# A change to a kernel

A Trainium2 kernel in Tile. Each change is traced through the code before it is run; then its result is given, and at the end why.

## The inputs

From the reference program:

~~~python
D_MODEL = 1024
BATCH = 1
SEQ = 1024
DEPTH = 1
DEC_BATCH = 1
DEC_SEQ = 32
PAST_LEN = 512
CHUNK = 64
D_MIX = 2 * D_MODEL
D_A = D_MIX // 4
D_B = D_MIX // 2
D_C = D_MIX // 4
CONV_A_W = 3
SSM_HEAD_DIM = 64
SSM_HEADS = D_B // SSM_HEAD_DIM
SSM_GROUPS = 2
SSM_STATE = 128
CONV_B_W = 4
D_XBC = D_B + 2 * SSM_GROUPS * SSM_STATE
SSD_CHUNK = CHUNK
CONV_C_W = 31
D_FF = ((8 * D_MODEL // 3 + 127) // 128) * 128
CONV_F_W = 3
D_IN = 3 * D_A + D_B + D_XBC + SSM_HEADS + 2 * D_C
EPS = 1e-5
kernel_name = 'hybrid_stream_encoder_step'
_first_inputs = setup_inputs
_narrow_inputs = setup_inputs
~~~

The reference program's inputs, by name, type and shape:

~~~text
x_prompt: float32 [1, 1024, 1024]
x_sample: float32 [1, 32, 1024]
state_conv_a: float32 [1, 1, 2, 512]
state_ssm: float32 [1, 1, 16, 64, 128]
state_conv_b: float32 [1, 1, 3, 1536]
state_conv_c: float32 [1, 1, 30, 512]
state_conv_ffn: float32 [1, 1, 2, 2816]
norm_mix_g: float32 [1, 1024]
w_in: float32 [1, 1024, 5136]
conv_a_w: float32 [1, 3, 512]
conv_b_w: float32 [1, 4, 1536]
conv_b_bias: float32 [1, 1536]
dt_bias: float32 [1, 16]
a_log: float32 [1, 16]
d_skip: float32 [1, 16]
ssm_norm_g: float32 [1, 1024]
conv_c_w: float32 [1, 31, 512]
conv_c_bias: float32 [1, 512]
ln_c_g: float32 [1, 512]
ln_c_b: float32 [1, 512]
w_out: float32 [1, 2048, 1024]
norm_ffn_g: float32 [1, 1024]
w_up: float32 [1, 1024, 5632]
conv_ffn_w: float32 [1, 3, 2816]
w_down: float32 [1, 2816, 1024]
final_norm_g: float32 [1024]
~~~

## The kernel

This version passes the check below. Parts that the changes do not touch are left out, as marked.

~~~python
from collections import deque
from contextlib import ExitStack
import concourse.bass as bass
import concourse.tile as tile
from concourse import mybir
from concourse.masks import make_identity
F32 = mybir.dt.float32
F32R = mybir.dt.float32r
ALU = mybir.AluOpType
AF = mybir.ActivationFunctionType
PSUM = bass.MemoryType.PSUM
DRAM = bass.MemoryType.DRAM
P = 128
D = 1024
# ... lines 15 to 25 stand in the diff
        self.credit = 0.0
    def add(self, gen, front=False):
        (self.tasks.appendleft if front else self.tasks.append)(gen)
    def pump(self, amount):
        self.credit = min(self.credit + amount, amount + 1.0)
        while self.tasks and self.credit > 0:
# ... lines 32 to 37 stand in the diff
        for _ in gen:
            pass
        if gen in self.tasks:
            self.tasks.remove(gen)
    def drain(self):
        while self.tasks:
            if next(self.tasks[0], None) is None:
                self.tasks.popleft()
# ... lines 46 to 56 left out
):
    nc = tc.nc
    v, act, pe, pool = nc.vector, nc.scalar, nc.tensor, nc.gpsimd
    ctx = ExitStack()
    with ctx:
        const = ctx.enter_context(tc.tile_pool(name="const", bufs=1))
# ... lines 63 to 73 stand in the diff
        ones = const.tile([P, P], F32, name="ones")
        v.memset(ones, 1.0)
        tri = const.tile([P, P], F32, name="tri")
        pool.affine_select(out=tri, in_=ones, compare_op=ALU.is_ge, fill=0.0, base=0,
# ... lines 78 to 84 stand in the diff
            return w[0, r0:r0 + D, c:c + P].rearrange("(k p) m -> p k m", p=P)
        units = []
        for f in range(4):
            units.append(("c_gate", f, [cols(w_in, 0, COL_G + 512 + f * P)]))
# ... lines 89 to 94 left out
        XBC = [8, 10, 0, 1, 2, 3, 9, 11, 4, 5, 6, 7]
# ... lines 96 to 119 left out
        index = {(kind, i): n for n, (kind, i, _) in enumerate(units)}
        raw, parts = {}, {}
        def load(n):
            if n >= len(units) or n in raw or n in parts:
                return
            kind, i, srcs = units[n]
            r = slot(1024, name=f"raw{n}")
            if kind == "dt":
                dma(out=r[:, 0:128].rearrange("p (k m) -> p k m", m=16),
                    in_=w_in[0, :, COL_DT:COL_DT + 16].rearrange("(k p) m -> p k m", p=P))
            else:
                dst = r.rearrange("p (k m) -> p k m", m=P)
                step = 8 // len(srcs)
                for j, s in enumerate(srcs):
                    dma(out=dst[:, j * step:(j + 1) * step, :], in_=s)
            raw[n] = r
# ... lines 136 to 155 left out
        def weights(n, ahead=1):
# ... lines 157 to 164 left out
        bg = Background()
        deferred = []
        ticks = []
# ... lines 168 to 174 left out
        psum = ExitStack()
        gps = psum.enter_context(tc.tile_pool(name="gps", bufs=3, space=PSUM))
        ops = psum.enter_context(tc.tile_pool(name="ops", bufs=1, space=PSUM))
        def bank(tag):
# ... lines 179 to 201 stand in the diff
            else:
# ... lines 203 to 209 stand in the diff
        def gapped(buf, k, c0, w):
            return [(o, n, (2 * k + t if s else k + t)) for o, t, n, s in split_tokens(c0, w)]
        def run_pieces(k):
            return [(0, 0, NP), (NP, NP + k, NS)]
        def conv_steps(out, buf, k, w_of, bias=None):
            L = NP + k + NS
            if bias is None:
                v.tensor_scalar(out=out[:, 0:L], in0=buf[:, 0:L], scalar1=w_of(0), scalar2=None,
                                op0=ALU.mult)
            else:
                v.tensor_scalar(out=out[:, 0:L], in0=buf[:, 0:L], scalar1=w_of(0), scalar2=bias,
                                op0=ALU.mult, op1=ALU.add)
            yield 0.7
            for j in range(1, k + 1):
                v.scalar_tensor_tensor(out=out[:, 0:L], in0=buf[:, j:j + L], scalar=w_of(j),
                                       in1=out[:, 0:L], op0=ALU.mult, op1=ALU.add)
                yield 1.35
        def pcol(c):
            return par[:, c:c + 1]
        def token_rows(t):
            return (x_prompt[0, t * P:(t + 1) * P, :], P) if t < 8 else (x_sample[0], NS)
        xt = []
        def load_x(t):
            src, n = token_rows(t)
            x = slot(1024, name=f"x{t}")
# ... lines 235 to 242 stand in the diff
             ("b_c", conv_c_bias[0].rearrange("(f p) -> f p", p=P), 4)],
            [("st_c", state_conv_c[0, 0].rearrange("k (f p) -> (k f) p", p=P), 120),
             ("g_ln", ln_c_g[0].rearrange("(f p) -> f p", p=P), 4),
             ("b_ln", ln_c_b[0].rearrange("(f p) -> f p", p=P), 4)],
            [("w_b", conv_b_w[0].rearrange("k (f p) -> (k f) p", p=P), 48),
# ... lines 248 to 250 left out
             ("st_a", state_conv_a[0, 0].rearrange("k (f p) -> (k f) p", p=P), 8),
# ... lines 252 to 328 stand in the diff
            pool.tensor_copy(buf[:, k + NP:2 * k + NP], st)
        def take_state(pack, buf, k, f):
            pool.tensor_copy(pack[:, 0, :, f], buf[:, NP:NP + k])
            pool.tensor_copy(pack[:, 1, :, f], buf[:, NP + k + NS:NP + 2 * k + NS])
        def give_state(pack, k, F, outs, tag):
            for j, dst in enumerate(outs):
# ... lines 335 to 337 left out
                act.activation(s[0:k * F, 0:P], b[0:k * F, 0:P], AF.Copy)
                dma(out=dst[0, 0].rearrange("k (f p) -> (k f) p", p=P), in_=s[0:k * F, 0:P])
        scope = ExitStack()
# ... lines 341 to 365 stand in the diff
            vt = slot(T, name="vt")
# ... lines 367 to 370 left out
            def e_v(j, c0, w, ps, vt=vt):
                act.activation(vt[:, c0:c0 + w], ps[:, 0:w], AF.Copy)
            def e_c(j, c0, w, ps, vt=vt, buf=buf, uc=uc, f=f):
# ... lines 374 to 379 left out
            def e_b(j, c0, w, ps, uc=uc, ya=ya, f=f):
                for o, t, n, s in split_tokens(c0, w):
                    u = t + 2 if s else t
                    v.tensor_tensor(out=ya[:, t:t + n], in0=ps[:, o:o + n], in1=uc[:, u:u + n],
# ... lines 384 to 399 stand in the diff
        etot = const.tile([P, 144], F32, name="etot")
        acd = dram.tile([16, T], F32, name="acd")
        ecd = dram.tile([16, T], F32, name="ecd")
        def dt_steps():
            wk = slot(1024, name="dtwork")
# ... lines 405 to 416 stand in the diff
            v.tensor_tensor(out=x[0:NS, 128:144], in0=b[0:NS, 128:144], in1=dtb[0:NS, :], op=ALU.add)
            v.scalar_tensor_tensor(out=e, in0=x, scalar=-1.0, in1=x, op0=ALU.mult, op1=ALU.max)
            act.activation(e, e, AF.Exp, scale=-1.0)
            yield 1.0
# ... lines 421 to 435 left out
            v.tensor_copy(dtv[0:NS, 128:144], x[0:NS, 128:144])
            dap = slot(288, name="dap")
            d3 = dap.rearrange("p (t h) -> p t h", h=32)
            v.memset(dap, 0.0)
# ... lines 440 to 446 stand in the diff
            pe.matmul(bd[:, 1], ones, d3[:, :, 0:16], start=True, stop=True)
            v.tensor_scalar(out=nacum, in0=b[:, 0:144], scalar1=-1.0, scalar2=None, op0=ALU.mult)
# ... lines 449 to 455 stand in the diff
                b = bank(tag)
                ts = range(4 * j, min(4 * j + 4, 9))
                o = 0
                for t in ts:
# ... lines 460 to 467 left out
        dt_task = dt_steps()
        bg.add(dt_task, front=True)
        xbc = {}
# ... lines 471 to 480 left out
        b_tasks = {}
        def xbc_unit(i):
            buf = slot(T + 6, name=f"bb{i}")
            put_state(buf, 3, "st_b", i, 12)
# ... lines 485 to 491 stand in the diff
        yc = []
        def layer_norm():
            a = cacc
# ... lines 495 to 539 left out
        y2 = [(g, c) for g in range(2) for c in range(9)]
        ssd = {"phase": 0, "j": 0}
        live = {}
        spool = []
        def chunk_cols(c):
            return (c * P, P) if c < 8 else (NP, NS)
        def s_fetch(j):
            if j >= len(y2):
                return
            g, c = y2[j]
            c0, q = chunk_cols(c)
            e = slot(1024, name="E")
            e3 = e[:, 0:8 * q].rearrange("p (h q) -> p h q", q=q)
            dma(out=e3[0:q], in_=acd[8 * g:8 * g + 8, c0:c0 + q].partition_broadcast(q))
            pool.affine_select(out=e3[0:q], in_=e3[0:q], compare_op=ALU.is_ge, fill=-1e30, base=0,
# ... lines 555 to 561 stand in the diff
                        in_=src[half].partition_broadcast(64))
            live[j] = {"e": e3, "ea": ea}
        state = {}
        def s_a(j):
            g, c = y2[j]
            c0, q = chunk_cols(c)
            xT = bank("xT")
            mb = bank("misc")
            for i in range(4):
                pe.transpose(xT[0:q, i * P:(i + 1) * P], xbc[4 * g + i][:, c0:c0 + q], ident)
            pe.transpose(mb[0:q, 0:P], xbc[8 + g][:, c0:c0 + q], ident)
            pe.matmul(mb[0:q, P:P + q], xbc[8 + g][:, c0:c0 + q], xbc[10 + g][:, c0:c0 + q],
                      start=True, stop=True)
            live[j].update(xT=xT, mb=mb)
        def s_b(j):
            g, c = y2[j]
            c0, q = chunk_cols(c)
            d = live[j]
            h0 = 16 * c + 8 * g
            xd = spool[0].tile([P, 512], F32, tag="xd", bufs=2, name="xd")
            v.tensor_tensor(out=xd[0:q].rearrange("p (h e) -> p h e", e=64),
                            in0=d["xT"][0:q].rearrange("p (h e) -> p h e", e=64),
                            in1=dtv[0:q, h0:h0 + 8].unsqueeze(2).to_broadcast([q, 8, 64]), op=ALU.mult)
            bt = spool[0].tile([P, P], F32, tag="bt", bufs=2, name="bt")
            act.activation(bt[0:q, :], d["mb"][0:q, 0:P], AF.Copy)
            xe = spool[0].tile([P, 512], F32, tag="xe", bufs=2, name="xe")
            pool.tensor_tensor(out=xe[0:q].rearrange("p (h e) -> p h e", e=64),
# ... lines 589 to 598 stand in the diff
            d = live[j]
            v.tensor_tensor(out=d["e"][0:q], in0=d["e"][0:q],
                            in1=d["mb"][0:q, P:P + q].unsqueeze(1).to_broadcast([q, 8, q]), op=ALU.mult)
        def s_d(j):
            g, c = y2[j]
# ... lines 604 to 609 stand in the diff
                for i in range(4):
                    pe.matmul(yo[:, i * q:(i + 1) * q], S[:, i * P:(i + 1) * P], cm, start=True, stop=True)
                d["yo"] = yo
            yd = bank("yd")
            for h in range(8):
# ... lines 615 to 623 stand in the diff
            d = live.pop(j)
            h0 = 16 * c + 8 * g
            if c == 0:
                S = state[g, False] = spool[0].tile([P, 512], F32, tag="S", bufs=2, name="S")
                v.tensor_copy(S, d["st"])
# ... lines 629 to 634 left out
                v.tensor_tensor(out=S, in0=S, in1=d["st"], op=ALU.add)
# ... lines 636 to 639 left out
                v.tensor_tensor(out=y[:, 0:4 * q], in0=d["yo"][:, 0:4 * q], in1=d["ea"][:, 0:4 * q],
                                op=ALU.mult)
                v.tensor_tensor(out=y[:, 0:4 * q], in0=y[:, 0:4 * q], in1=d["yd"][:, 0:4 * q], op=ALU.add)
            for i in range(4):
                t = 4 * g + i
                o = xbc[t][:, c0:c0 + q]
                v.scalar_tensor_tensor(out=o, in0=o, scalar=dskip[:, t:t + 1], in1=y[:, i * q:(i + 1) * q],
                                       op0=ALU.mult, op1=ALU.add)
            if c >= 7:
                give_ssm(g, c == 8)
# ... lines 650 to 656 stand in the diff
                pe.transpose(b[:, i * P:(i + 1) * P], si[:, i, :], ident)
            S = state[g, True] = spool[0].tile([P, 512], F32, tag="S", bufs=2, name="S")
            v.tensor_copy(S, b)
        def give_ssm(g, sample):
            S = state.pop((g, sample))
# ... lines 662 to 713 stand in the diff
                q = slot(T, name="ysq") if ssb else slot(T, name="ssb")
                act.activation(q, xbc[t], AF.Square)
                if ssb:
                    v.tensor_tensor(out=ssb[0], in0=ssb[0], in1=q, op=ALU.add)
                    yield 1.3
                else:
                    ssb.append(q)
        def split_y(t):
# ... lines 722 to 757 stand in the diff
                s = small("zs")
                act.activation(s[:, 0:w], ps[:, 0:w], AF.Copy)
                def put():
                    dma(out=zd[t][:, c0:c0 + w], in_=s[:, 0:w])
# ... lines 762 to 771 stand in the diff
                y = yc[k - 4]
            else:
# ... lines 774 to 818 stand in the diff
            split_y(t)
        rb = slot(T, name="rb")
        for c0, w in CH:
            rms_factor(rb, ssb[0], c0, w, "misc")
        ssb.clear()
        rpool = scope.enter_context(tc.tile_pool(name="res", bufs=1))
        res, fH, fL = [], [], []
        ss2 = slot(T, name="ss2")
        yH = [gH[t] for t in range(8)]
        yL = [gL[t] for t in range(8)]
        gH.clear()
        gL.clear()
        for m in range(8):
# ... lines 832 to 837 left out
            def e_o2(j, c0, w, ps, m=m, r=r, a=a, b=b):
                s = small("o2")
                gk = pcol(at["gf"] + m)
# ... lines 841 to 844 left out
                v.scalar_tensor_tensor(out=b[:, c0:c0 + w], in0=rc, scalar=gk,
                                       in1=a[:, c0:c0 + w].bitcast(F32), op0=ALU.mult, op1=ALU.subtract)
                if m == 0:
                    act.activation(ss2[:, c0:c0 + w], rc, AF.Square)
                else:
# ... lines 850 to 856 stand in the diff
            rms_factor(rf, ss2, c0, w, "misc")
# ... lines 858 to 864 stand in the diff
        def up_group(fs):
            for f in fs:
# ... lines 867 to 875 left out
                        for _ in conv_steps(ca, buf, 2, lambda i: pcol(at["w_f"] + NF * i + f)):
# ... lines 877 to 881 left out
                def e_u(j, c0, w, ps):
                    for o, t, n, s in split_tokens(c0, w):
                        u = t + 2 if s else t
                        v.tensor_tensor(out=p[:, t:t + n], in0=ps[:, o:o + n], in1=ca[:, u:u + n],
# ... lines 886 to 892 stand in the diff
                mid[f] = (a, b)
        def down_group(fs, last=False):
            n0 = index["down", fs[0]]
            ws = [weights(n0 + i, 1) for i in range(len(fs))]
# ... lines 897 to 903 stand in the diff
                o = ps[:, 0:w]
                for i, ((hi, lo), (a, b)) in enumerate(zip(ws, ms)):
# ... lines 906 to 910 left out
                v.tensor_tensor(out=rc, in0=rc, in1=o, op=ALU.add)
                if last and m == 7:
                    final(j)
# ... lines 914 to 939 stand in the diff
            if g == len(GROUPS) - 1:
# ... lines 941 to 943 left out
        dma(out=gb, in_=final_norm_g.partition_broadcast(P))
        gbc.append(gb)
# ... lines 946 to 952 stand in the diff
        'norm_ffn_g', 'w_up', 'conv_ffn_w', 'w_down', 'final_norm_g']
_STATES = [(1, 1, 2, 512), (1, 1, 16, 64, 128), (1, 1, 3, 1536), (1, 1, 30, 512), (1, 1, 2, 2816)]
_OUTS = [(1, 1024, 1024), (1, 32, 1024)] + _STATES + _STATES
def kernel(**inputs):
# ... lines 957 to 961 left out
    for name in _INS:
        a = _np.ascontiguousarray(inputs[name])
        arrays[f"in_{name}_dram"] = a
# ... lines 965 to 971 stand in the diff
~~~

## The check

Each version is built for the chip and then run in the instruction-level simulator with its race detector on. The run must end, and the outputs must be finite and agree with the reference within bounds. A version can fail by a data race, a semaphore race, a deadlock, NaN or inf, wrong values, a read of memory that it has not written, or a refusal by the build. The simulator fills memory that was never written with NaN and refuses most reads of bytes that still belong to an earlier tile. Tile gives a tile its slot at its first write; tiles of one tag take their slots in the order in which the code first writes them, while other ready work may be reordered; a deadlock over slots is found when the kernel is built.

## Change 1, to the kernel above

~~~diff
--- before.py
+++ after.py
@@ -15,11 +15,13 @@
 NP = 1024
 NS = 32
 T = NP + NS
-CH = [(0, 384), (384, 384), (768, 288)]
+CH = [(0, 256), (256, 384), (640, 416)]
+TILES = [(0, 1), (2, 3, 4), (5, 6, 7, 8)]
 FF = 2816
 NF = FF // P
 EPS = 1e-5
 COL_V, COL_B, COL_C, COL_Z, COL_X, COL_DT, COL_G = 0, 512, 1024, 1536, 2560, 4096, 4112
+PAUSE = float('inf')
 class Background:
     def __init__(self):
         self.tasks = deque()
@@ -32,6 +34,8 @@
             cost = next(self.tasks[0], None)
             if cost is None:
                 self.tasks.popleft()
+            elif cost is PAUSE:
+                self.credit = 0.0
             else:
                 self.credit -= cost
     def finish(self, gen):
@@ -63,11 +67,12 @@
         dram = ctx.enter_context(tc.tile_pool(name="dram", bufs=1, space=DRAM))
         stage = ctx.enter_context(tc.tile_pool(name="stage", bufs=4))
         slots = ctx.enter_context(tc.tile_pool(name="slots", bufs=SLOTS))
-        ctx.enter_context(tc.manual_schedule())
+        if MANUAL:
+            ctx.enter_context(tc.manual_schedule())
         def slot(cols, dtype=F32, name="s"):
             return slots.tile([P, cols], dtype, tag="s", name=name)
         def small(name, bufs=4):
-            return stage.tile([P, 384], F32, tag="c", name=name)
+            return stage.tile([P, 416], F32, tag="c", name=name)
         dma = nc.sync.dma_start
         ident = const.tile([P, P], F32, name="ident")
         make_identity(nc, ident)
@@ -78,7 +83,7 @@
                            pattern=[[1, P]], channel_multiplier=-1)
         eps = const.tile([P, 1], F32, name="eps")
         v.memset(eps, EPS)
-        par = const.tile([P, 512], F32, name="par")
+        par = const.tile([P, 520], F32, name="par")
         sel = const.tile([P, 16], F32, name="sel")
         v.tensor_tensor(out=sel, in0=ident[:, 0:16], in1=ident[:, 32:48], op=ALU.add)
         def cols(w, r0, c):
@@ -179,23 +184,21 @@
             if tag == "g":
                 return gps.tile([P, 512], F32, tag="g", name="g")
             return ops.tile([P, 512], F32, tag=tag, name=tag)
-        def product(n, aH, aL, evac, amount, kouter=False, ahead=1):
+        def three(o, hi, lo, aH, aL, k, first, last, c0, w):
+            x, y = aH[k][:, c0:c0 + w], aL[k][:, c0:c0 + w]
+            pe.matmul(o, hi[:, k, :], x, start=first, stop=False)
+            if lo is None:
+                pe.matmul(o, hi[:, k, :], y, start=False, stop=last)
+                return
+            pe.matmul(o, hi[:, k, :], y, start=False, stop=False)
+            pe.matmul(o, lo[:, k, :], x, start=False, stop=last)
+        def product(n, aH, aL, evac, amount, kouter=False, ahead=1, K=tuple(range(8))):
             hi, lo = weights(n, ahead)
-            K = range(len(aH))
-            last = len(aH) - 1
-            def three(ps, k, c0, w):
-                o = ps[:, 0:w]
-                pe.matmul(o, hi[:, k, :], aH[k][:, c0:c0 + w], start=(k == 0), stop=False)
-                if lo is None:
-                    pe.matmul(o, hi[:, k, :], aL[k][:, c0:c0 + w], start=False, stop=(k == last))
-                    return
-                pe.matmul(o, hi[:, k, :], aL[k][:, c0:c0 + w], start=False, stop=False)
-                pe.matmul(o, lo[:, k, :], aH[k][:, c0:c0 + w], start=False, stop=(k == last))
             if kouter:
                 banks = [bank("g") for _ in CH]
                 for k in K:
                     for ps, (c0, w) in zip(banks, CH):
-                        three(ps, k, c0, w)
+                        three(ps[:, 0:w], hi, lo, aH, aL, k, k == K[0], k == K[-1], c0, w)
                 for j, (c0, w) in enumerate(CH):
                     evac(j, c0, w, banks[j])
                     tick(amount)
@@ -203,7 +206,7 @@
                 for j, (c0, w) in enumerate(CH):
                     ps = bank("g")
                     for k in K:
-                        three(ps, k, c0, w)
+                        three(ps[:, 0:w], hi, lo, aH, aL, k, k == K[0], k == K[-1], c0, w)
                     evac(j, c0, w, ps)
                     tick(amount)
             del parts[n]
@@ -235,8 +238,8 @@
             dma(out=x[0:n, :], in_=src)
             xt.append(x)
         ROWS = [
-            [("gm", norm_mix_g[0].rearrange("(f p) -> f p", p=P), 8),
-             ("w_f", conv_ffn_w[0].rearrange("k (f p) -> (k f) p", p=P), 66),
+            [("gm", norm_mix_g[0].rearrange("(f p) -> f p", p=P), 8)],
+            [("w_f", conv_ffn_w[0].rearrange("k (f p) -> (k f) p", p=P), 66),
              ("st_f", state_conv_ffn[0, 0].rearrange("k (f p) -> (k f) p", p=P), 44),
              ("gf", norm_ffn_g[0].rearrange("(f p) -> f p", p=P), 8)],
             [("w_c", conv_c_w[0].rearrange("k (f p) -> (k f) p", p=P), 124),
@@ -252,77 +255,99 @@
              ("g_s", ssm_norm_g[0].rearrange("(f p) -> f p", p=P), 8)],
         ]
         at = {}
-        rows_t = []
-        def load_rows(i):
+        rows_t = {}
+        def load_rows(i, start=dma):
             r = const.tile([P, P], F32, tag="rows", bufs=2, name=f"rows{i}")
             n = 0
+            base = 0 if i == 0 else P * i - 120
             for name, src, k in ROWS[i]:
-                dma(out=r[n:n + k, :], in_=src)
-                at[name] = P * i + n
+                start(out=r[n:n + k, :], in_=src)
+                at[name] = base + n
                 n += k
-            rows_t.append((r, n))
+            rows_t[i] = (r, n, base)
         def turn_rows(i):
-            r, n = rows_t[i]
+            r, n, base = rows_t[i]
             b = bank("misc")
             pe.transpose(b[:, 0:n], r[0:n, :], ident[0:n, 0:n])
-            v.tensor_copy(par[:, P * i:P * i + n], b[:, 0:n])
-        load_rows(0)
-        for t in range(3):
+            v.tensor_copy(par[:, base:base + n], b[:, 0:n])
+        for t in TILES[0]:
             load_x(t)
         load(0)
-        load_rows(1)
         load(1)
-        for t in range(3, 6):
+        for t in TILES[1]:
             load_x(t)
-        for t in range(6, 9):
+        load(2)
+        load(3)
+        for t in TILES[2]:
             load_x(t)
-        turn_rows(0)
-        turn_rows(1)
+        load_rows(0, nc.scalar.dma_start)
+        hH = [slot(T, F32R, name=f"hH{k}") for k in range(8)]
+        hL = [slot(T, F32R, name=f"hL{k}") for k in range(8)]
+        ssx = const.tile([P, 16], F32, name="ssx")
+        hxs = {}
+        def normalize(t, on_vector):
+            n = P if t < 8 else NS
+            h = hxs[t] = slot(1024, name=f"hx{t}")
+            r = ssx[0:n, t:t + 1]
+            x = xt[t][0:n, :]
+            if on_vector:
+                v.scalar_tensor_tensor(out=h[0:n, :], in0=x, scalar=1.0, in1=x, op0=ALU.mult,
+                                       op1=ALU.mult, accum_out=r)
+            else:
+                act.activation(h[0:n, :], x, AF.Square, accum_out=r)
+            act.activation(r, r, AF.Sqrt, scale=1.0 / D, bias=eps[0:n])
+            yield
+            v.reciprocal(out=r, in_=r)
+            v.tensor_scalar(out=h[0:n, :], in0=x, scalar1=r, scalar2=None, op0=ALU.mult)
+        def turn(j, k, tag):
+            c0, w = CH[j]
+            b = bank(tag)
+            o = 0
+            for t in TILES[j]:
+                n = P if t < 8 else NS
+                pe.transpose(b[:, o:o + n], hxs[t][0:n, k * P:(k + 1) * P], ident[0:n, 0:n])
+                o += n
+            gk = pcol(at["gm"] + k)
+            act.activation(hH[k][:, c0:c0 + w], b[:, 0:w], AF.Copy, scale=gk)
+            v.scalar_tensor_tensor(out=hL[k][:, c0:c0 + w], in0=b[:, 0:w], scalar=gk,
+                                   in1=hH[k][:, c0:c0 + w].bitcast(F32),
+                                   op0=ALU.mult, op1=ALU.subtract)
+        def prepare(j):
+            steps = [normalize(t, i % 2 == 1) for i, t in enumerate(TILES[j])]
+            for g in steps:
+                next(g)
+            yield
+            for g in steps:
+                next(g, None)
+            yield
+            for k in range(8):
+                turn(j, k, ("xT", "misc", "yo", "yd", "st")[k % 5])
+                if k in (3,):
+                    yield
+        with tc.manual_schedule():
+            act.activation(ssx[:, 15:16], eps, AF.Sqrt)
+            turn_rows(0)
+            steps = [normalize(t, t == 1) for t in TILES[0]]
+            for g in steps:
+                next(g)
+            for g in steps:
+                next(g, None)
+            for k in range(8):
+                turn(0, k, ("xT", "misc", "yo", "yd", "st", "xT", "misc", "yo")[k])
+                if k == 0:
+                    convert(0)
         dskip = const.tile([P, 8], F32, name="dskip")
         dtb = const.tile([P, 16], F32, name="dtb")
         ahd = const.tile([P, 16], F32, name="ahd")
-        hH = [slot(T, F32R, name=f"hH{k}") for k in range(8)]
-        hL = [slot(T, F32R, name=f"hL{k}") for k in range(8)]
-        ssx = const.tile([P, 16], F32, name="ssx")
-        banks_all = ["g", "xT", "g", "misc", "g", "yo", "yd", "st"]
-        for j, (c0, w) in enumerate(CH):
-            ts = range(3 * j, 3 * j + 3)
-            hx = []
-            for t in ts:
-                n = P if t < 8 else NS
-                h = slot(1024, name=f"hx{t}")
-                act.activation(h[0:n, :], xt[t][0:n, :], AF.Square, accum_out=ssx[0:n, t:t + 1])
-                act.activation(ssx[0:n, t:t + 1], ssx[0:n, t:t + 1], AF.Sqrt, scale=1.0 / D,
-                               bias=eps[0:n])
-                v.reciprocal(out=ssx[0:n, t:t + 1], in_=ssx[0:n, t:t + 1])
-                v.tensor_scalar(out=h[0:n, :], in0=xt[t][0:n, :], scalar1=ssx[0:n, t:t + 1],
-                                scalar2=None, op0=ALU.mult)
-                hx.append((h, n))
-            if j == 0:
-                convert(0)
-            for k in range(8):
-                b = bank(banks_all[k])
-                o = 0
-                for h, n in hx:
-                    pe.transpose(b[:, o:o + n], h[0:n, k * P:(k + 1) * P], ident[0:n, 0:n])
-                    o += n
-                gk = pcol(at["gm"] + k)
-                act.activation(hH[k][:, c0:c0 + w], b[:, 0:w], AF.Copy, scale=gk)
-                v.scalar_tensor_tensor(out=hL[k][:, c0:c0 + w], in0=b[:, 0:w], scalar=gk,
-                                       in1=hH[k][:, c0:c0 + w].bitcast(F32),
-                                       op0=ALU.mult, op1=ALU.subtract)
-            if j == 0:
-                convert(1)
-        del xt
-        load_rows(2)
-        load_rows(3)
-        turn_rows(2)
-        turn_rows(3)
-        for half in range(2):
-            dma(out=dskip[64 * half:64 * half + 64, :],
-                in_=d_skip[0].rearrange("(t h) -> h t", h=2)[half].partition_broadcast(64))
-        dma(out=dtb, in_=dt_bias[0].partition_broadcast(P))
-        dma(out=ahd, in_=a_log[0].partition_broadcast(P))
+        def load_vectors():
+            for i in (2, 3, 4, 1):
+                load_rows(i)
+                turn_rows(i)
+            for half in range(2):
+                dma(out=dskip[64 * half:64 * half + 64, :],
+                    in_=d_skip[0].rearrange("(t h) -> h t", h=2)[half].partition_broadcast(64))
+            dma(out=dtb, in_=dt_bias[0].partition_broadcast(P))
+            dma(out=ahd, in_=a_log[0].partition_broadcast(P))
         def put_state(buf, k, name, f, F):
             pool.memset(buf[:, 0:k], 0.0)
             st = par[:, at[name]:at[name] + k * F].rearrange("p (k f) -> p k f", f=F)[:, :, f]
@@ -341,25 +366,78 @@
         cpool = scope.enter_context(tc.tile_pool(name="cbuf", bufs=1))
         cpack = cpool.tile([P, 2, 30, 4], F32, name="cpack")
         cacc = []
+        c_tasks = []
         def conv_c(f, buf):
             a = slot(NP + 30 + NS, name=f"cacc{f}")
             cacc.append(a)
-            yield from conv_steps(a, buf, 30, lambda j: pcol(at["w_c"] + 4 * j + f),
-                                  pcol(at["b_c"] + f))
-        for f in range(4):
-            buf = cpool.tile([P, 60 + T], F32, name=f"cb{f}")
-            put_state(buf, 30, "st_c", f, 4)
-            sg = slot(T, name="sg")
-            def gate(j, c0, w, ps, sg=sg):
+            steps = conv_steps(a, buf, 30, lambda j: pcol(at["w_c"] + 4 * j + f), pcol(at["b_c"] + f))
+            while True:
+                with tc.high_priority(offset=PRIO[2]):
+                    c = next(steps, None)
+                if c is None:
+                    return
+                yield c
+        bufs = [cpool.tile([P, 60 + T], F32, name=f"cb{f}") for f in range(4)]
+        sgs = {}
+        def e_gate(f):
+            sgs[f] = sg = slot(T, name="sg")
+            def evac(j, c0, w, ps):
                 act.activation(sg[:, c0:c0 + w], ps[:, 0:w], AF.Sigmoid)
-            def val(j, c0, w, ps, sg=sg, buf=buf):
+            return evac
+        def e_val(f):
+            sg, buf = sgs.pop(f), bufs[f]
+            def evac(j, c0, w, ps):
                 for o, n, b in gapped(buf, 30, c0, w):
                     v.tensor_tensor(out=buf[:, b:b + n], in0=ps[:, o:o + n],
                                     in1=sg[:, c0 + o:c0 + o + n], op=ALU.mult)
-            product(index["c_gate", f], hH, hL, gate, 2.9)
-            product(index["c_val", f], hH, hL, val, 2.4)
-            take_state(cpack, buf, 30, f)
-            bg.add(conv_c(f, buf))
+            return evac
+        def after_val(f):
+            put_state(bufs[f], 30, "st_c", f, 4)
+            take_state(cpack, bufs[f], 30, f)
+            c_tasks.append(conv_c(f, bufs[f]))
+            bg.add(c_tasks[-1])
+        def first_products():
+            ns = [index["c_gate", 0], index["c_val", 0], index["c_gate", 1], index["c_val", 1]]
+            evacs = [e_gate(0), e_val(0), e_gate(1), e_val(1)]
+            for j, (c0, w) in enumerate(CH):
+                nxt = prepare(j + 1) if j < 2 else iter(())
+                for q in range(4):
+                    hi, lo = (convert(ns[q]), parts[ns[q]])[1]
+                    ps = bank("g")
+                    if j == 0 and q == 0:
+                        for k in range(8):
+                            for x in (hH, hL):
+                                pe.matmul(ps[:, 0:w], hi[:, k, :], x[k][:, c0:c0 + w],
+                                          start=(k == 0 and x is hH), stop=False)
+                        for k in range(8):
+                            pe.matmul(ps[:, 0:w], lo[:, k, :], hH[k][:, c0:c0 + w], start=False,
+                                      stop=(k == 7))
+                    else:
+                        for k in range(8):
+                            three(ps[:, 0:w], hi, lo, hH, hL, k, k == 0, k == 7, c0, w)
+                    evacs[q](j, c0, w, ps)
+                    if j == 0 and q < 3:
+                        convert(ns[q + 1])
+                    if j == 0 and q == 3:
+                        load_vectors()
+                    next(nxt, None)
+                for _ in nxt:
+                    pass
+                if j == 0:
+                    load(4)
+                if j == 1:
+                    load(5)
+                    convert(4)
+            for n in ns:
+                del parts[n]
+        first_products()
+        del xt
+        after_val(0)
+        after_val(1)
+        for f in (2, 3):
+            product(index["c_gate", f], hH, hL, e_gate(f), PUMP[0])
+            product(index["c_val", f], hH, hL, e_val(f), PUMP[1])
+            after_val(f)
         apack = const.tile([P, 2, 2, 4], F32, name="apack")
         yad = [dram.tile([P, T], F32, name=f"yad{f}") for f in range(4)]
         for f in range(4):
@@ -384,16 +462,16 @@
                                     op=ALU.mult)
                 if j == 2:
                     deferred.append(lambda: dma(out=yad[f], in_=ya))
-            product(index["a_v", f], hH, hL, e_v, 2.9)
-            product(index["a_c", f], hH, hL, e_c, 1.4)
+            product(index["a_v", f], hH, hL, e_v, PUMP[2])
+            product(index["a_c", f], hH, hL, e_c, PUMP[3])
             take_state(apack, buf, 2, f)
-            product(index["a_b", f], hH, hL, e_b, 2.3)
+            product(index["a_b", f], hH, hL, e_b, PUMP[4])
         give_state(cpack, 30, 4, (p_conv_c, s_conv_c), "yo")
         give_state(apack, 2, 4, (p_conv_a, s_conv_a), "yd")
         dts = slot(T, name="dts")
         def e_dt(j, c0, w, ps):
             act.activation(dts[:, c0:c0 + w], ps[:, 0:w], AF.Copy)
-        product(index["dt", 0], hH, hL, e_dt, 2.0)
+        product(index["dt", 0], hH, hL, e_dt, PUMP[5])
         dtv = const.tile([P, 144], F32, name="dtv")
         dend = const.tile([P, 144], F32, name="dend")
         nacum = const.tile([P, 144], F32, name="nacum")
@@ -405,12 +483,12 @@
             x, e, r, s, q, m = (wk[:, 144 * i:144 * i + 144] for i in range(6))
             b = bank("misc")
             v.memset(wk, 0.0)
-            act.activation(ahd, ahd, AF.Exp)
+            tc.keep_in_program_order(act.activation(ahd, ahd, AF.Exp))
             for t in range(9):
                 n = P if t < 8 else NS
                 pe.matmul(b[0:n, 16 * t:16 * t + 16], dts[:, t * P:t * P + n], sel,
                           start=True, stop=True)
-            yield 1.0
+            yield PAUSE
             v.tensor_tensor(out=x[:, 0:128].rearrange("p (t h) -> p t h", h=16),
                             in0=b[:, 0:128].rearrange("p (t h) -> p t h", h=16),
                             in1=dtb.unsqueeze(1).to_broadcast([P, 8, 16]), op=ALU.add)
@@ -440,7 +518,7 @@
             v.scalar_tensor_tensor(out=d3[:, :, 0:16], in0=dtv.rearrange("p (t h) -> p t h", h=16),
                                    scalar=-1.0, in1=ahd.unsqueeze(1).to_broadcast([P, 9, 16]),
                                    op0=ALU.mult, op1=ALU.mult)
-            yield 2.0
+            yield PAUSE
             b = bank("misc")
             bd = b[:, 0:288].rearrange("p (a t h) -> p a t h", a=2, h=16)
             pe.matmul(bd[:, 0], tri, d3[:, :, 0:16], start=True, stop=True)
@@ -449,7 +527,7 @@
             v.tensor_tensor(out=dend, in0=b[:, 144:288], in1=nacum, op=ALU.add)
             act.activation(etot, b[:, 144:288], AF.Exp)
             act.activation(dend, dend, AF.Exp)
-            yield 1.0
+            yield PAUSE
             ac = slot(T, name="ac")
             ec = slot(T, name="ec")
             for j, tag in enumerate(("yo", "yd", "st")):
@@ -485,7 +563,7 @@
             def evac(j, c0, w, ps):
                 for o, n, b in gapped(buf, 3, c0, w):
                     act.activation(buf[:, b:b + n], ps[:, o:o + n], AF.Copy)
-            product(index["xbc", i], hH, hL, evac, 2.9)
+            product(index["xbc", i], hH, hL, evac, PUMP[6])
             take_state(bpack, buf, 3, i)
             b_tasks[i] = conv_b(i, buf)
             bg.add(b_tasks[i], front=True)
@@ -555,7 +633,7 @@
                                pattern=[[0, 8], [1, q]], channel_multiplier=-1)
             ea = None
             if c > 0:
-                ea = spool[0].tile([P, 512], F32, tag="ea", bufs=2, name="ea")
+                ea = spool[0].tile([P, 512], F32, tag="ea", bufs=3, name="ea")
                 src = ecd[8 * g:8 * g + 8, c0:c0 + q].rearrange("(i h) q -> h i q", h=2)
                 for half in range(2):
                     dma(out=ea[64 * half:64 * half + 64, 0:4 * q].rearrange("p (i q) -> p i q", q=q),
@@ -589,10 +667,14 @@
                                in0=xd[0:q].rearrange("p (h e) -> p h e", e=64),
                                in1=dend[0:q, h0:h0 + 8].unsqueeze(2).to_broadcast([q, 8, 64]),
                                op=ALU.mult)
+            d.update(xd=xd, bt=bt, xe=xe)
+        def s_exp(j):
+            g, c = y2[j]
+            c0, q = chunk_cols(c)
+            h0 = 16 * c + 8 * g
+            e = live[j]["e"]
             for h in range(8):
-                act.activation(d["e"][0:q, h, :], d["e"][0:q, h, :], AF.Exp,
-                               bias=nacum[0:q, h0 + h:h0 + h + 1])
-            d.update(xd=xd, bt=bt, xe=xe)
+                act.activation(e[0:q, h, :], e[0:q, h, :], AF.Exp, bias=nacum[0:q, h0 + h:h0 + h + 1])
         def s_c(j):
             g, c = y2[j]
             c0, q = chunk_cols(c)
@@ -604,6 +686,8 @@
             c0, q = chunk_cols(c)
             d = live[j]
             cm = xbc[10 + g][:, c0:c0 + q]
+            st = d["st"] = bank("st")
+            pe.matmul(st, d["bt"][0:q, :], d["xe"][0:q, :], start=True, stop=True)
             if c > 0:
                 S = state[g, c == 8]
                 yo = bank("yo")
@@ -615,9 +699,7 @@
                 o = 64 * (h % 2)
                 pe.matmul(yd[o:o + 64, (h // 2) * q:(h // 2 + 1) * q], d["xd"][0:q, 64 * h:64 * h + 64],
                           d["e"][0:q, h, :], start=True, stop=True)
-            st = bank("st")
-            pe.matmul(st, d["bt"][0:q, :], d["xe"][0:q, :], start=True, stop=True)
-            d.update(yd=yd, st=st)
+            d.update(yd=yd)
         def s_e(j):
             g, c = y2[j]
             c0, q = chunk_cols(c)
@@ -650,7 +732,7 @@
             if c == 7:
                 take_ssm(g)
         def take_ssm(g):
-            si = spool[0].tile([P, 4, P], F32, tag="ssi", bufs=1, name="ssi")
+            si = slot(512, name="ssi").rearrange("p (t n) -> p t n", n=P)
             dma(out=si, in_=state_ssm[0, 0].rearrange("(t h) p n -> (h p) t n", h=2)[:, 4 * g:4 * g + 4, :])
             b = bank("st")
             for i in range(4):
@@ -662,52 +744,55 @@
             b = bank("yo")
             for i in range(4):
                 pe.transpose(b[:, i * P:(i + 1) * P], S[:, i * P:(i + 1) * P], ident)
-            so = spool[0].tile([P, 4, P], F32, tag="ssi", bufs=1, name="sso")
+            so = slot(512, name="sso").rearrange("p (t n) -> p t n", n=P)
             act.activation(so.rearrange("p t n -> p (t n)"), b, AF.Copy)
             dst = (s_ssm if sample else p_ssm)[0, 0].rearrange("(t h) p n -> (h p) t n", h=2)
             dma(out=dst[:, 4 * g:4 * g + 4, :], in_=so)
         def ssd_tick():
-            j, ph = ssd["j"], ssd["phase"]
-            n = len(y2)
-            if j > n:
-                return
-            if ph == 0:
-                if j < n and y2[j] == (1, 0):
-                    for i in (9, 11, 4, 5, 6, 7):
-                        bg.finish(b_tasks[i])
+            j, n = ssd["j"], len(y2)
+            if ssd["phase"] == 0:
+                if j < n:
+                    s_a(j)
                 if j > 0:
                     s_d(j - 1)
                 if j < n:
-                    s_a(j)
-            elif ph == 1:
+                    s_b(j)
+                    s_c(j)
+            else:
+                if j + 1 < n:
+                    s_exp(j + 1)
                 if j > 0:
                     s_e(j - 1)
-                s_fetch(j + 1)
-                if j < n:
-                    s_b(j)
-                else:
-                    ticks.clear()
-                    ssd["j"] = n + 1
+                if j + 2 < n:
+                    s_fetch(j + 2)
                 if j == 9:
                     bg.add(gate_y(0))
-            else:
-                s_c(j)
-            ssd["phase"] = (ph + 1) % 3
-            if ph == 2:
+                if j == n:
+                    ticks.clear()
+                    bg.add(gate_y(1))
+                    scope.close()
                 ssd["j"] += 1
+            ssd["phase"] ^= 1
         zd = [dram.tile([P, T], F32, name=f"zd{t}") for t in range(8)]
         z_done = set()
         gH, gL = {}, {}
         ssb = []
         def gate_y(g):
+            zs = {}
+            def fetch(t):
+                zs[t] = slot(T, name="zr")
+                dma(out=zs[t], in_=zd[t])
             for i in range(4):
                 t = 4 * g + i
                 while t not in z_done:
-                    yield 100.0
-                z = slot(T, name="zr")
-                dma(out=z, in_=zd[t])
-                yield 100.0
-                yield 100.0
+                    yield PAUSE
+                if i == 0:
+                    fetch(t)
+                    yield PAUSE
+                    yield PAUSE
+                if i < 3:
+                    fetch(t + 1)
+                z = zs.pop(t)
                 act.activation(z, z, AF.Silu)
                 v.tensor_tensor(out=xbc[t], in0=xbc[t], in1=z, op=ALU.mult)
                 yield 1.3
@@ -722,36 +807,36 @@
             gk = pcol(at["g_s"] + t)
             gH[t] = slot(T, F32R, name=f"gH{t}")
             gL[t] = slot(T, F32R, name=f"gL{t}")
-            act.activation(gH[t], xbc[t], AF.Copy, scale=gk)
-            v.scalar_tensor_tensor(out=gL[t], in0=xbc[t], scalar=gk, in1=gH[t].bitcast(F32),
-                                   op0=ALU.mult, op1=ALU.subtract)
+            with tc.high_priority(offset=PRIO[1]):
+                act.activation(gH[t], xbc[t], AF.Copy, scale=gk)
+                v.scalar_tensor_tensor(out=gL[t], in0=xbc[t], scalar=gk, in1=gH[t].bitcast(F32),
+                                       op0=ALU.mult, op1=ALU.subtract)
             del xbc[t]
         def rms_factor(dst, src, c0, w, tag):
             b = bank(tag)
             pe.matmul(b[:, 0:w], ones, src[:, c0:c0 + w], start=True, stop=True)
             act.activation(dst[:, c0:c0 + w], b[:, 0:w], AF.Sqrt, scale=1.0 / D, bias=eps)
             v.reciprocal(out=dst[:, c0:c0 + w], in_=dst[:, c0:c0 + w])
-        ln_added = False
-        for n, i in enumerate(XBC):
+        for i in XBC:
             xbc_unit(i)
-            if n == 6:
-                bg.finish(dt_task)
-                for k in (8, 10, 0, 1, 2, 3):
-                    bg.finish(b_tasks[k])
-                todo, deferred[:] = deferred[:], []
-                for fn in todo:
-                    fn()
-                while len(cacc) < 4 or bg.tasks:
-                    if next(bg.tasks[0], None) is None:
-                        bg.tasks.popleft()
-                    if not bg.tasks:
-                        break
-                scope.close()
-                scope = ExitStack()
-                spool.append(scope.enter_context(tc.tile_pool(name="scan", bufs=1)))
-                bg.add(layer_norm())
+        for task in c_tasks:
+            bg.finish(task)
+        scope.close()
+        scope = ExitStack()
+        spool.append(scope.enter_context(tc.tile_pool(name="scan", bufs=1)))
+        bg.add(layer_norm())
+        def start_scan():
+            ssd["wait"] = ssd.get("wait", 3) - 1
+            if ssd["wait"] == 2:
                 s_fetch(0)
-                ticks.append(ssd_tick)
+            elif ssd["wait"] == 1:
+                for task in b_tasks.values():
+                    bg.finish(task)
+                s_fetch(1)
+            else:
+                s_exp(0)
+                ticks[:] = [ssd_tick]
+        ticks.append(start_scan)
         give_state(bpack, 3, 12, (p_conv_b, s_conv_b), "g")
         for t in range(8):
             def e_z(j, c0, w, ps, t=t):
@@ -762,10 +847,12 @@
                     if j == 2:
                         z_done.add(t)
                 deferred.append(put)
-            product(index["z", t], hH, hL, e_z, 1.5, kouter=(t == 7))
+            product(index["z", t], hH, hL, e_z, PUMP[7], kouter=(t == 7))
         del hH, hL
+        left = 0.0
         while len(yc) < 4:
-            next(bg.tasks[0])
+            left += next(bg.tasks[0])
+        print("left before o1", left) if DEBUG else None
         oH, oL = [], []
         for k in (4, 5, 6, 7, 0, 1, 2, 3):
             if k >= 4:
@@ -774,45 +861,54 @@
                 y = slot(T, name=f"yar{k}")
                 dma(out=y, in_=yad[k])
             a, b = slot(T, F32R, name=f"oH{k}"), slot(T, F32R, name=f"oL{k}")
-            act.activation(a, y, AF.Copy)
-            v.tensor_tensor(out=b, in0=y, in1=a.bitcast(F32), op=ALU.subtract)
+            with tc.high_priority(offset=PRIO[0]):
+                act.activation(a, y, AF.Copy)
+                v.tensor_tensor(out=b, in0=y, in1=a.bitcast(F32), op=ALU.subtract)
             oH.append(a)
             oL.append(b)
         yc.clear()
         oH = oH[4:] + oH[:4]
         oL = oL[4:] + oL[:4]
         r1d = [dram.tile([P, T], F32, name=f"r1d{m}") for m in range(8)]
-        xs_pool = const.tile([NS, D], F32, name="xsm")
-        dma(out=xs_pool, in_=x_sample[0])
-        for m in range(8):
-            xm = slot(1024, name="xm")
+        xs_row = slot(1024, name="xsr")
+        dma(out=xs_row[0:NS, :], in_=x_sample[0])
+        xms = {}
+        def load_xm(m):
+            xm = xms[m] = slot(1024, name="xm")
             dma(out=xm.rearrange("p (t d) -> p t d", d=P),
                 in_=x_prompt[0].rearrange("(t p) d -> p t d", p=P)[:, :, m * P:(m + 1) * P])
+        load_xm(0)
+        for m in range(8):
+            xm = xms.pop(m)
+            if m < 7:
+                load_xm(m + 1)
             def e_o1(j, c0, w, ps, m=m, xm=xm):
-                b = bank("g")
-                for i in range(3):
-                    t = 3 * j + i
+                b = bank("g" if ticks else "misc")
+                for i, t in enumerate(TILES[j]):
                     if t < 8:
                         pe.transpose(b[:, i * P:(i + 1) * P], xm[:, t * P:(t + 1) * P], ident)
                     else:
-                        pe.transpose(b[:, i * P:i * P + NS], xs_pool[:, m * P:(m + 1) * P],
+                        pe.transpose(b[:, i * P:i * P + NS], xs_row[0:NS, m * P:(m + 1) * P],
                                      ident[0:NS, 0:NS])
                 s = small("xts")
                 act.activation(s[:, 0:w], b[:, 0:w], AF.Copy)
                 r = small("r1")
                 v.tensor_tensor(out=r[:, 0:w], in0=ps[:, 0:w], in1=s[:, 0:w], op=ALU.add)
                 deferred.append(lambda: dma(out=r1d[m][:, c0:c0 + w], in_=r[:, 0:w]))
-            product(index["o1", m], oH, oL, e_o1, 2.0, kouter=False)
-            if m == 7:
-                del xm
+            product(index["o1", m], oH, oL, e_o1, PUMP[8], kouter=(m in (0, 7)), K=(4, 5, 6, 7, 0, 1, 2, 3))
+        del xm, xs_row
         while ticks:
             ssd_tick()
         for fn in deferred:
             fn()
         deferred.clear()
-        bg.add(gate_y(1))
-        bg.drain()
-        scope.close()
+        left = 0.0
+        while bg.tasks:
+            c = next(bg.tasks[0], None)
+            left += 0 if c in (None, PAUSE) else c
+            if c is None:
+                bg.tasks.popleft()
+        print("left before o2", left) if DEBUG else None
         scope = ExitStack()
         del oH, oL
         for t in range(8):
@@ -850,7 +946,7 @@
                     q = small("o2q")
                     act.activation(q[:, 0:w], rc, AF.Square)
                     v.tensor_tensor(out=ss2[:, c0:c0 + w], in0=ss2[:, c0:c0 + w], in1=q[:, 0:w], op=ALU.add)
-            product(index["o2", m], yH, yL, e_o2, 0.0)
+            product(index["o2", m], yH, yL, e_o2, 0.0, kouter=(m == 0))
         del yH, yL
         rf = slot(T, name="rf")
         for c0, w in CH:
@@ -858,7 +954,8 @@
         del ss2, rb
         psum.close()
         psum = ExitStack()
-        gps = psum.enter_context(tc.tile_pool(name="gps2", bufs=8, space=PSUM))
+        gps = psum.enter_context(tc.tile_pool(name="gps2", bufs=BANKS, space=PSUM))
+        fps = psum.enter_context(tc.tile_pool(name="fps", bufs=8 - BANKS, space=PSUM))
         fpack = const.tile([P, 2, 2, NF], F32, name="fpack")
         mid = {}
         gbc = []
@@ -886,7 +983,7 @@
                                         op=ALU.mult)
                 product(index["gate", f], fH, fL, e_g, 0.0)
                 take_state(fpack, buf, 2, f)
-                product(index["up", f], fH, fL, e_u, 0.0)
+                product(index["up", f], fH, fL, e_u, 0.0, ahead=(2 if f % 2 and f > 1 else 1))
                 a, b = slot(T, F32R, name=f"mH{f}"), slot(T, F32R, name=f"mL{f}")
                 act.activation(a, p, AF.Copy)
                 v.tensor_tensor(out=b, in0=p, in1=a.bitcast(F32), op=ALU.subtract)
@@ -897,7 +994,7 @@
             ms = [mid.pop(f) for f in fs]
             order = [(m, j) for m in range(8) for j in range(3)]
             if last:
-                order = [(m, j) for j in range(3) for m in range(8)]
+                order = [(m, j) for j in (2, 1, 0) for m in range(8)]
             for m, j in order:
                 c0, w = CH[j]
                 ps = bank("g")
@@ -914,26 +1011,25 @@
             for i in range(len(fs)):
                 del parts[n0 + i]
         def final(j):
-            for t in range(3 * j, 3 * j + 3):
+            for u, t in enumerate(TILES[j]):
                 n = P if t < 8 else NS
                 y = slot(1024, name="y")
-                b = [bank("g") for _ in range(2)]
+                b = [fps.tile([P, 512], F32, tag="f", name="f") for _ in range(2)]
                 for k in range(8):
                     pe.transpose(b[k // 4][0:n, (k % 4) * P:(k % 4 + 1) * P], res[k][:, t * P:t * P + n], ident)
-                q = ssx[:, 0:16]
+                q = ssx[0:n, 2 * u:2 * u + 2]
                 for i in range(2):
                     act.activation(y[0:n, 512 * i:512 * i + 512], b[i][0:n, :], AF.Square,
-                                   accum_out=q[0:n, 2 * (t % 3) + i:2 * (t % 3) + i + 1])
-                r = q[0:n, 8 + t % 3:9 + t % 3]
-                v.tensor_tensor(out=r, in0=q[0:n, 2 * (t % 3):2 * (t % 3) + 1],
-                                in1=q[0:n, 2 * (t % 3) + 1:2 * (t % 3) + 2], op=ALU.add)
+                                   accum_out=q[:, i:i + 1])
+                r = ssx[0:n, 8 + u:9 + u]
+                v.tensor_tensor(out=r, in0=q[:, 0:1], in1=q[:, 1:2], op=ALU.add)
                 act.activation(r, r, AF.Sqrt, scale=1.0 / D, bias=eps[0:n])
                 v.reciprocal(out=r, in_=r)
                 for i in range(2):
                     v.scalar_tensor_tensor(out=y[0:n, 512 * i:512 * i + 512], in0=b[i][0:n, :], scalar=r,
                                            in1=gbc[0][0:n, 512 * i:512 * i + 512], op0=ALU.mult, op1=ALU.mult)
-                dst = y_prompt[0, t * P:(t + 1) * P, :] if t < 8 else y_sample[0]
-                dma(out=dst, in_=y[0:n, :])
+                    dst = y_prompt[0, t * P:(t + 1) * P, :] if t < 8 else y_sample[0]
+                    dma(out=dst[:, 512 * i:512 * i + 512], in_=y[0:n, 512 * i:512 * i + 512])
         up_group(GROUPS[0])
         for g in range(1, len(GROUPS)):
             up_group(GROUPS[g])
@@ -946,7 +1042,12 @@
         down_group(GROUPS[-1], last=True)
         psum.close()
         scope.close()
-SLOTS = 43
+SLOTS = 44
+PUMP = (3.3, 2.9, 3.3, 2.0, 2.8, 3.3, 3.3, 2.0, 2.0)
+DEBUG = False
+MANUAL = False
+PRIO = (300, 300, -1000)
+BANKS = 6
 _INS = ['x_prompt', 'x_sample', 'state_conv_a', 'state_ssm', 'state_conv_b', 'state_conv_c',
         'state_conv_ffn', 'norm_mix_g', 'w_in', 'conv_a_w', 'conv_b_w', 'conv_b_bias', 'dt_bias',
         'a_log', 'd_skip', 'ssm_norm_g', 'conv_c_w', 'conv_c_bias', 'ln_c_g', 'ln_c_b', 'w_out',
@@ -965,7 +1066,7 @@
         args.append(nc.dram_tensor(f"in_{name}_dram", a.shape, mybir.dt.from_np(a.dtype), kind="ExternalInput").ap())
     for i, shape in enumerate(_OUTS):
         args.append(nc.dram_tensor(f"out_{i}_dram", shape, F32, kind="ExternalOutput").ap())
-    with tile.TileContext(nc) as tc:
+    with tile.TileContext(nc, schedule_with_timeline_sim=True) as tc:
         hybrid_stream_encoder_step(tc, *args)
     r = _run(nc, [arrays], core_ids=[0])
     return tuple(r.results[0][f"out_{i}_dram"] for i in range(len(_OUTS)))
~~~

### Trace

1. Hunks in order.
- `CH` becomes (0,256), (256,384), (640,416). `TILES` and `PAUSE` are new, and `pump` zeroes its credit at `PAUSE`.
- `manual_schedule` is conditional (`MANUAL = False`). `small` grows to 416 columns and `par` to 520.
- `three` moves out, and `product` gains `K`.
- Row loading is reordered (`rows_t` a dict, new bases).
- The head is rebuilt from `normalize`, `turn`, `prepare`, `first_products`.
- Conv C tasks go to `c_tasks`; pump amounts come from `PUMP`; dt steps yield `PAUSE`.
- Scan: `ea` gets 3 buffers, `s_exp` is split off, `st` is written earlier, `ssi`/`sso` move to slots, and a chunk takes two ticks, not three.
- The scan starts after all xbc units through `start_scan`.
- o1: `xm` is prefetched, `e_o1` takes `bank("g" if ticks else "misc")`, and `kouter=(m in (0, 7))`.
- o2 m=0 becomes kouter. The tail uses `gps2` with 6 banks and `fps` with 2. SLOTS is 44.

2. `CH`: 256+384+416 = 1056 = T. Tiles (0,1) give 256 columns, (2,3,4) give 384, and (5,6,7,8) give 3*128+32 = 416. The widest matmul over a chunk has 416 fp32 = 1664 bytes, inside a 2048-byte bank. `small` at 416 holds the widest chunk.

3. `par` bases: rows 0 occupies 0..7. Rows i begins at 128*i-120, so 8, 136, 264, 392. Row set 1 has 66+44+8 = 118 columns, ending at 126. Set 4 begins at 392 and with at most 128 rows ends at 520. No overlap, and the width fits. The reads of "gm" in `turn` follow `turn_rows(0)`. The conv C coefficients are read by tasks added in `after_val`, after `load_vectors()` ran at j=0, q=3. They are written before their first reader.

4. Head banks: is a bank rewritten while still needed? `turn` uses one bank at a time over five tags, and its readers (`act.activation`, then `scalar_tensor_tensor`) follow at once without another bank. `ps = bank("g")` has three buffers, and the gate and value evacuations take none. In `evacs`, `e_gate(0)` is evaluated before `e_val(0)` pops `sgs[0]`. `hxs[t]` for chunk j+1 is written in `prepare(j+1)`, which the four `next(nxt, None)` calls complete before chunk j+1 starts. The first group of q=0 starts at k=0 with hH and stops at k=7, so the bank sees one start. Closed.

5. `ssx`: normalize uses columns 0..8 and the table warm-up column 15. In `final`, u is 0..3, so q covers columns 0..7 and r covers 8..11. q and r are disjoint. The first `act.activation(ssx[:, 15:16], eps, AF.Sqrt)` reads the memset `eps`. Closed.

6. Is `acd` written before `s_fetch(0)` now that `bg.finish(dt_task)` is gone? Twelve xbc units give 36 pumps of 3.3. If conv B's cost is about that of its steps, 0.7+3*1.35 = 4.75 a unit, some pump per unit is left for dt. Lines of `conv_b` and part of `dt_steps` are left out. In addition `bg.finish` of the conv C tasks leaves dt alone. The margin of about a dozen steps makes completion likely, though the omitted lines decide it.

7. Scan rotation. Tick 1 of `start_scan`: wait 2, `s_fetch(0)`. Tick 2: wait 1, the conv B tasks finish, `s_fetch(1)`. Tick 3: wait 0, `s_exp(0)`, and ticks becomes `[ssd_tick]`. For j=0, phase 0 runs s_a(0), s_b(0), s_c(0); phase 1 runs s_exp(1), s_fetch(2). For j=1, phase 0 has s_a(1) take new xT and misc, whose chunk-0 readers were already issued, then s_d(0). `ea` for fetch 4 comes after s_e(1), so chunks 1, 2, 3 fit three buffers. `xd` uses two buffers: s_d(j-1) is issued before s_b(j). Last: j=18, phase 0 runs s_d(17); phase 1 runs s_e(17), clears ticks and closes the scope. That is 19*2 = 38 ssd ticks, plus 3 starting ticks, 41 in all.

8. o1, m=0: are there enough "g" banks? The pool is `gps = ... tile_pool(name="gps", bufs=3, space=PSUM)`, and `bank("g")` draws on it. With `kouter` true, `banks = [bank("g") for _ in CH]` holds three tiles, and the k loop writes all three before any evacuation. Then `evac(0, ...)` calls `e_o1`, which does `b = bank("g" if ticks else "misc")`.

9. Is `ticks` empty by then? The z phase is 8 products of 3 chunks, 24 ticks. The body of `tick` is left out, but the old schedule gives a measure: 57 phases were fitted into 15+24+24 = 63 ticks, which agrees with one call per tick. `ssd["phase"]` also advances once per call. After 24 ticks, 3 are spent on starting and 21 on ssd, so j is 10 with phase 1 next. `ticks` is therefore nonempty at m=0, and the tag chosen is "g". `while len(yc) < 4` does not advance the scan.

10. The fourth "g" tile is first written by `pe.transpose(b[:, i * P:...], xm...)`. It needs a slot from banks[0], banks[1] or banks[2]. banks[0] is freed only after `v.tensor_tensor(out=r, in0=ps, in1=s)`. That reads `s`, written by `act.activation(s, b, Copy)`, which reads the very `b` waiting for the slot. banks[1] and banks[2] are read by still later evacuations, whose transposes queue behind. The chain is circular: transpose → release of banks[0] → tensor_tensor → activation → transpose. Removing the manual schedule does not help, since data dependencies form the cycle. The passing version had `kouter=False`, with only `ps` and `b` live.

11. m=7: by tick 41 (z 24 + o1 17, in m=5) ticks is empty, so "misc" is used and that product would be sound. o2 m=0 with kouter: the printed part of `e_o2` takes no bank. z t=7 with kouter: `e_z` takes none either.

12. Tail: `gps2` 6 + `fps` 2 = 8 banks. `final` holds two f tiles and releases them before the next tile's. `order` with j = 2, 1, 0 ends each j at m=7, and res columns of that j are complete then.

13. Space: slots gain one of 1086*4 = 4344 bytes, padded to 4352, small 4*128 = 512 and par 32, while `xsm` (4096) goes. The net growth is 800 bytes. The total cannot be formed from the printed lines.

14. Weighing: the cycle in step 10 holds on every schedule so long as the scan is still running at m=0, which 41 ticks against 24 supports. It would be found when the kernel is built. Lesser risks are the dt completion in step 6 and the space in step 13. The forecast is a deadlock over the three "g" PSUM slots in the first o1 product.

Verdict before the run: it deadlocks (chance of passing: 8 in 100).

### Result

The version deadlocked.

~~~text
DeadlockException: Deadlock detected!
Tile g_5134 (needed by I-5135, InstMatmult from kernel.py::889) is waiting for a slot of tag 'g' (without tag= or offset=, a tile's tag is its name) of pool 'gps' (bufs=3); all of that tag's slots are held by g_5059, g_5060, g_5061.
Tile lo46_5855 (needed by I-5857, InstTensorTensor from kernel.py::159) is waiting for a slot of tag 's' of pool 'slots' (bufs=44); all of that tag's slots are held by hi42_5052, hi43_5261, hi44_5464, hi45_5656, hi46_5854, lo42_5053, lo43_5262, lo44_5465, lo45_5657, oH0_5016, oH1_5022, oH2_5028, oH3_5034, oH4_4998, oH5_5002, oH6_5006, oH7_5010, oL0_5017, oL1_5023, oL2_5029, oL3_5035, oL4_4999, oL5_5003, oL6_5007, oL7_5011, raw46_5468, raw47_5660, ssb_5168, xbc0_2769, xbc11_3269, xbc1_2870, xbc2_2972, xbc3_3073, xbc4_3367, xbc5_3465, xbc6_3563, xbc7_3681, xm_5048, xm_5050, xm_5259, xm_5462, xm_ [cut]
If the tiles on a line above must be live at the same time, raise bufs= for their tag or give some of them another tag.
  line 1069, in kernel: with tile.TileContext(nc, schedule_with_timeline_sim=True) as tc:
~~~

## Trying a fix

Steps 8 to 10 found it: g_5134, wanted at kernel.py line 889, is the transpose bank of `e_o1`; g_5059 to g_5061 are the three `kouter` banks. The second line, cut off, is likely the backlog behind it. `misc` has no pending reader between ticks, so it can serve throughout.

~~~diff
--- before.py
+++ after.py
@@ -884,5 +884,5 @@
                 load_xm(m + 1)
             def e_o1(j, c0, w, ps, m=m, xm=xm):
-                b = bank("g" if ticks else "misc")
+                b = bank("misc")
                 for i, t in enumerate(TILES[j]):
                     if t < 8:
~~~

Each `misc` tile of `s_a` is read by `s_b` and `s_c` in the same tick, before the next `e_o1`, and printed scan steps take no "g" tile, so the three banks drain in order while `kouter` stays. The queued xm and hi/lo tiles should then release. Main risks: the 44 slots may still be too few once the scan and prefetch overlap, and the left-out parts of `dt_steps` and the tick body. The first fault should be gone. Chance of passing: 77 in 100.

The patched version passed the check.

The run confirms that taking `misc` removes the deadlock and that the 44 slots suffice; the patched version was not run on a chip. It does not isolate which left-out lines of `dt_steps` and `tick` matter. The sentence that `misc` has no pending reader between ticks is too wide: it holds for the printed scan steps, but `dt_steps` keeps a `misc` tile across its first `yield PAUSE` and reads it afterwards. The argument therefore also needs `dt_steps` to be past that point before the first `e_o1`, and no background task to hold a `misc` tile across a yield during o1. That rests on left-out lines, those of `layer_norm` among them; the passing run is the evidence for it. The patch cures the fault and keeps `kouter` at m = 0. It orders more than needed: for m = 1 to 5 the transposes made during the scan now share the one "misc" buffer with `s_a`. No other printed place needs mending.

## Why change 1 failed

The rule that decides the case, one slot per live tile of a tag, comes from the message. A product that holds every slot of its tag leaves none for a callback whose output the release of those slots depends on, and no order of the other ready work breaks such a circle. In the earlier passing kernel `kouter=False` kept only `ps` and `b` live, two of three.

On a chip. The build stops while the instructions are being ordered, so no program exists and nothing reaches a chip.

The trace in hindsight. The forecast before the run was right, and steps 8 and 10 decided it. One number in step 9 is false: "57 phases". The old code cleared `ticks` at phase 1 of j = 18, so the calls were 18*3+2 = 56. The inference of one call per tick rested on the left-out body of `tick`, and `while ticks:` would have finished any remainder. The new counts hold, given one call per tick: 3 start ticks, 21 scan ticks by the first o1 product, 41 in all. Step 6's "margin of about a dozen steps" is a guess over left-out lines of `conv_b` and `dt_steps`. The result settles that `ticks` was nonempty at m = 0, since the waiting transpose had chosen tag 'g'. The patched version keeps the doubts of steps 6 and 13, and neither stopped it.

To carry over. When a product is switched to hold one PSUM tile per column chunk before evacuating, count the tiles its evacuation callback takes from the same tag, following any condition such as `if ticks` to its value at that moment. Three held of three leaves none for the callback.
